# A change to a kernel

A Trainium2 kernel in Tile. Each change is traced through the code before it is run; then its result is given, and at the end why.

## The inputs

From the reference program:

~~~python
D_MODEL = 1024
BATCH = 1
SEQ = 2048
DEPTH = 1
DEC_BATCH = 8
DEC_SEQ = 8
PAST_LEN = 16384
PAGE_SIZE = 128
RET_HEADS = 4
RET_DK = 128
RET_DV = 128
RET_W = RET_HEADS * RET_DV
GDN_HEADS = 4
GDN_DK = 128
GDN_DV = 128
GDN_W = GDN_HEADS * GDN_DV
MIX_W = RET_W + GDN_W
GDN_CONV_CH = 2 * GDN_HEADS * GDN_DK + GDN_HEADS * GDN_DV
CONV_W = 4
CHUNK = 64
D_FF = 4 * D_MODEL
ROPE_BASE = 10000.0
EPS = 1e-6
IN_SIZES = (RET_HEADS * RET_DK, RET_HEADS * RET_DK, RET_W, RET_W, GDN_CONV_CH, GDN_W, GDN_HEADS, GDN_HEADS)
IN_W = 2 * RET_HEADS * RET_DK + 2 * RET_W + GDN_CONV_CH + GDN_W + 2 * GDN_HEADS
kernel_name = "hybrid_retention_gated_delta_step"
_drawn_inputs = setup_inputs
def setup_inputs(seed: int = 0) -> dict:
    key = jax.random.key(seed)
    ks = jax.random.split(key, 20)
    f32 = jnp.float32
    nrm = lambda k, s, sc: jax.random.normal(k, s, f32) * sc
    gain = lambda k, s: 1.0 + 0.02 * jax.random.normal(k, s, f32)
    dt = jnp.exp(jax.random.uniform(ks[17], (DEPTH, GDN_HEADS), f32, np.log(1e-3), np.log(1e-1)))
    return {
        "x_prompt": nrm(ks[0], (BATCH, SEQ, D_MODEL), 1.0),
        "x_sample": nrm(ks[1], (DEC_BATCH, DEC_SEQ, D_MODEL), 1.0),
        "state_ret": nrm(ks[2], (DEPTH, DEC_BATCH, RET_HEADS, RET_DK, RET_DV), 0.05),
        "state_gdn": nrm(ks[3], (DEPTH, DEC_BATCH, GDN_HEADS, GDN_DK, GDN_DV), 0.05),
        "state_conv": nrm(ks[4], (DEPTH, DEC_BATCH, CONV_W - 1, GDN_CONV_CH), 1.0),
        "pre_mix_w": gain(ks[5], (DEPTH, D_MODEL)),
        "w_in": nrm(ks[6], (DEPTH, D_MODEL, IN_W), D_MODEL ** -0.5),
        "conv_w": nrm(ks[7], (DEPTH, CONV_W, GDN_CONV_CH), CONV_W ** -0.5),
        "A_log": jnp.log(jax.random.uniform(ks[8], (DEPTH, GDN_HEADS), f32, 1.0, 16.0)),
        "dt_bias": dt + jnp.log(-jnp.expm1(-dt)),
        "ret_norm_w": gain(ks[9], (DEPTH, RET_DV)),
        "gdn_norm_w": gain(ks[10], (DEPTH, GDN_DV)),
        "w_out": nrm(ks[11], (DEPTH, MIX_W, D_MODEL), MIX_W ** -0.5),
        "post_mix_w": gain(ks[12], (DEPTH, D_MODEL)),
        "pre_mlp_w": gain(ks[13], (DEPTH, D_MODEL)),
        "w_up": nrm(ks[14], (DEPTH, D_MODEL, D_FF), D_MODEL ** -0.5),
        "w_down": nrm(ks[15], (DEPTH, D_FF, D_MODEL), D_FF ** -0.5),
        "post_mlp_w": gain(ks[16], (DEPTH, D_MODEL)),
    }
def setup_inputs(seed=0):
    import zlib
    import numpy as np
    out = dict(_drawn_inputs(seed))
    spreads = {}
    factors = {'ret_norm_w': 48.806,
     'gdn_norm_w': 49.581,
     'post_mix_w': 10.523,
     'pre_mlp_w': 34.263,
     'post_mlp_w': 59.728}
    for name, (base, spread) in spreads.items():
        noise = np.random.default_rng([zlib.crc32(name.encode()), seed]).standard_normal(out[name].shape)
        drawn = base * np.exp(spread * noise) if base else spread * noise
        out[name] = __import__('jax').numpy.asarray(drawn.astype(out[name].dtype))
    for name, factor in factors.items():
        out[name] = (out[name] * factor).astype(out[name].dtype)
    return out
~~~

## The kernel

This version passes the check below. Parts that the changes do not touch are left out, as marked.

~~~python
from contextlib import ExitStack
import numpy as np
import concourse.bass as bass
import concourse.tile as tile
from concourse import mybir
from concourse._compat import with_exitstack
F32 = mybir.dt.float32
F32R = mybir.dt.float32r
AF = mybir.ActivationFunctionType
ALU = mybir.AluOpType
AX = mybir.AxisListType
P = 128
D_MODEL = 1024
T = 512
NC = T // P
NS = 64
NSEQ = 8
LS = 8
H = 4
DK = 128
PAST = 16384
EPS = 1e-6
KT = D_MODEL // P
UNIT = 256
NU = 264
NF = 8
NG = 4
MMB = 3
LEVELS = (16, 32, 64)
SLEVELS = (1, 2, 4)
BB = 16
NB16 = P // BB
_GAMMA = [1.0 - 2.0 ** (-5.0 - h) for h in range(H)]
C_ID = 0
C_U = 128
C_L = 256
C_M = 384
C_BD = C_M + 128 * len(LEVELS)
C_BS = C_BD + 128
C_US = C_BS + 128
C_LS = C_US + NS
C_MS = C_LS + NS
C_BM = C_MS + NS * len(SLEVELS)
C_VD = C_BM + NSEQ
C_ER = C_VD + H
C_VDS = C_ER + H
C_ERS = C_VDS + H
C_END = C_ERS + H
def level_mask(i, s):
    return (i[:, None] // (2 * s) == i[None, :] // (2 * s)) & (i[:, None] // s % 2 == 0) & (i[None, :] // s % 2 == 1)
# ... lines 51 to 75 left out
def rope_table(nb):
    exps = -np.arange(0, DK, 2, dtype=np.float32) / np.float32(DK)
    inv = (10000.0 ** exps.astype(np.float64)).astype(np.float32)
    pos = np.concatenate([np.arange(nb * T, dtype=np.float32), np.tile(np.arange(LS, dtype=np.float32) + np.float32(PAST), NSEQ),
                          np.zeros(P - NS, np.float32)])
    ang = (pos[:, None] * inv[None, :]).astype(np.float32)
    cos, sin = np.cos(ang.astype(np.float64)), np.sin(ang.astype(np.float64))
    t = np.concatenate([cos, -sin, sin], axis=1).astype(np.float32)
    t = t.reshape(-1, P, 3 * (DK // 2))
    return np.ascontiguousarray(t.transpose(1, 0, 2))
class Weave:
    def __init__(self):
        self.t = 0.0
        self.ev = {}
        self.side = []
    def signal(self, key, lat=0.0):
        self.ev[key] = self.t + lat
    def _at(self, w):
        if isinstance(w, str):
            return self.ev.get(w)
        return w
    def spawn(self, gen, wait=0.0):
        self.side.append([wait, gen])
    def _step(self):
        for e in self.side:
# ... lines 101 to 109 left out
    def _skip(self, extra=None):
        ats = [a for a in [self._at(e[0]) for e in self.side] + [extra] if a is not None]
        assert ats, "streams wait on each other"
        self.t = max(self.t, min(ats))
# ... lines 114 to 127 left out
@with_exitstack
def hybrid_kernel(ctx: ExitStack, tc: tile.TileContext, I, O, NB: int, SB: int):
    nc = tc.nc
    PS = bass.MemoryType.PSUM
    NTM = T + NS
    WB = 6
    W = Weave()
    US = 1000.0
    LAT = dict(dve=1.4 * US, small=1.1 * US, act=1.3 * US, conv=9 * US, dma=4.6 * US)
    const = ctx.enter_context(tc.tile_pool(name="const", bufs=1))
    wk = ctx.enter_context(tc.tile_pool(name="wk", bufs=1))
    sm = ctx.enter_context(tc.tile_pool(name="sm", bufs=2))
    mmp = ctx.enter_context(tc.tile_pool(name="mmp", bufs=MMB, space=PS))
    mxp = ctx.enter_context(tc.tile_pool(name="mxp", bufs=8 - MMB, space=PS))
    uid = [0]
    def nm(s):
        uid[0] += 1
        return f"{s}_{uid[0]}"
    def page(shape, tag, dt=F32, bufs=1):
        return wk.tile(shape, dt, tag=tag, name=nm(tag), bufs=bufs)
    def small(shape, tag, dt=F32, bufs=2):
        return sm.tile(shape, dt, tag=tag, name=nm(tag), bufs=bufs)
    def mm():
        return mmp.tile([P, 512], F32, tag="mm", name=nm("mm"))
    def mx():
        return mxp.tile([P, 512], F32, tag="mx", name=nm("mx"))
    def junk():
        return small([P, P], "junk", bufs=1)
    V, A, G = nc.vector, nc.scalar, nc.gpsimd
    def act(out, in_, f, **kw):
        return A.activation(out, in_, f, **kw)
    def stt(out, in0, scalar, in1, op0, op1):
        return V.scalar_tensor_tensor(out=out, in0=in0, scalar=scalar, in1=in1, op0=op0, op1=op1)
    def tt(out, a, b, op, eng=None):
        return (eng or V).tensor_tensor(out=out, in0=a, in1=b, op=op)
    def tsc(out, a, s1, s2, op0, op1=None, eng=None):
        if op1 is None:
            return (eng or V).tensor_scalar(out=out, in0=a, scalar1=s1, scalar2=None, op0=op0)
        return (eng or V).tensor_scalar(out=out, in0=a, scalar1=s1, scalar2=s2, op0=op0, op1=op1)
    def matmul(out, lhsT, rhs, start=True, stop=True):
        n = 1
        for d in rhs.shape[1:]:
            n *= d
        W.t += 0.422 * n if rhs.dtype == F32R else max(213.0, 1.69 * n)
        return tc.keep_in_program_order(nc.tensor.matmul(out, lhsT, rhs, start=start, stop=stop))
    def transpose(out, in_, rows):
        W.t += 109.0
        return tc.keep_in_program_order(nc.tensor.transpose(out, in_, ident[:rows, :rows]))
    cst = const.tile([P, C_END], F32, name="cst")
    nc.sync.dma_start(cst, I["cst"])
    ident = cst[:, C_ID:C_ID + P]
    U = cst[:, C_U:C_U + P]
    L = cst[:, C_L:C_L + P]
# ... lines 181 to 187 left out
    Lr = const.tile([P, P], F32R, name="Lr")
    V.tensor_copy(Lr, L)
    Lsr = const.tile([NS, NS], F32R, name="Lsr")
    V.tensor_copy(Lsr, Ls)
    ones = const.tile([P, P], F32, name="ones")
    V.memset(ones, 1.0)
    mhalf = const.tile([P, 8], F32, name="mhalf")
    V.memset(mhalf, -0.5)
    xs = const.tile([NC * NB16, BB, BB], F32, name="xs")
    V.memset(xs, 0.0)
    for i in range(BB):
        V.memset(xs[:, i, i:i + 1], 1.0)
    vec = const.tile([P, 2 * KT + 2], F32, name="vec")
    nc.sync.dma_start(vec, I["vec"])
    wpre = vec[:, 0:KT]
    nw = const.tile([P, 2], F32, name="nw")
    tsc(nw, vec[:, 2 * KT:2 * KT + 2], 0.5, None, ALU.mult)
    cw = const.tile([P, 12, 4], F32, name="cw")
    nc.sync.dma_start(cw, I["conv_w"])
    tsc(cw, cw, 0.5, None, ALU.mult)
    ad = const.tile([P, 2, H], F32, name="ad")
    nc.sync.dma_start(ad, I["ad"].rearrange("(o a) h -> o a h", o=1).to_broadcast([P, 2, H]))
    negA = const.tile([P, H], F32, name="negA")
    act(negA, ad[:, 0, :], AF.Exp)
    tsc(negA, negA, -1.0, None, ALU.mult)
    dtb = ad[:, 1, :]
    hist = const.tile([P, 12, 3], F32, name="hist")
    V.memset(hist, 0.0)
    scv = const.tile([P, 12, NSEQ, 3], F32, name="scv")
    nc.sync.dma_start(scv, I["state_conv"])
    Sr = const.tile([P, H, P], F32, name="Sr")
    Sg = const.tile([P, H, P], F32, name="Sg")
    V.memset(Sr, 0.0)
    V.memset(Sg, 0.0)
    def rsqrt(out, in_, n):
        tt(out, in_, mhalf[:in_.shape[0], :n], ALU.pow, eng=G)
    v4 = lambda ps: ps.rearrange("p (c d) -> p c d", c=NC)
    bc4 = lambda ap: ap.unsqueeze(1).to_broadcast([P, NC, P])
    per4 = lambda ap: ap.unsqueeze(2).to_broadcast([P, NC, P])
    def load_unit(src, ncol):
        his, los = [], []
        for hf in range(2):
            raw = page([P, 4, NU], "wraw", bufs=3)
            nc.sync.dma_start(raw[:, :, :ncol], src[:, 4 * hf:4 * hf + 4, :])
            for q in range(2):
                hi = page([P, 2, NU], "whi", F32R, bufs=WB)
                lo = page([P, 2, NU], "wlo", F32R, bufs=WB)
                r = raw[:, 2 * q:2 * q + 2, :ncol]
                act(hi[:, :, :ncol], r, AF.Copy)
                tt(lo[:, :, :ncol], r, hi[:, :, :ncol].bitcast(F32), ALU.subtract)
                his.append(hi)
                los.append(lo)
        return (lambda k: his[k // 2][:, k % 2, :]), (lambda k: los[k // 2][:, k % 2, :])
    def gemm_tm(ps, a, wu, c0, rows, ncol, ks=range(KT), first=True, last=True):
        ahi, alo = a
        whi, wlo = wu
        ks = list(ks)
        for n, k in enumerate(ks):
            lh, ll = ahi[:, k, c0:c0 + rows], alo[:, k, c0:c0 + rows]
            matmul(ps, lh, whi(k)[:, :ncol], start=(first and n == 0), stop=False)
            matmul(ps, lh, wlo(k)[:, :ncol], start=False, stop=False)
            matmul(ps, ll, whi(k)[:, :ncol], start=False, stop=(last and n == len(ks) - 1))
            if n % 2 == 1:
                yield
    def gemm_fm(ps, a, wu, m, n0, n1):
        ahi, alo = a
        whi, wlo = wu
        for k in range(KT):
            wh, wl = whi(k)[:, m * P:(m + 1) * P], wlo(k)[:, m * P:(m + 1) * P]
            matmul(ps, wh, ahi[:, k, n0:n1], start=(k == 0), stop=False)
            matmul(ps, wh, alo[:, k, n0:n1], start=False, stop=False)
            matmul(ps, wl, ahi[:, k, n0:n1], start=False, stop=(k == KT - 1))
            yield
    atag = ["qk", "qkT", "pv", "gt", "XX"]
    xtag = ["mt", "Ss", "kv", "ym", "rope"]
    class Block:
        def __init__(self, b):
            self.b = b
            self.samp = b == SB
            self.NT = T + (NS if self.samp else 0)
            self.nt = NC + (1 if self.samp else 0)
            self.tiles = [(t * P, P) for t in range(NC)] + ([(T, NS)] if self.samp else [])
            self.halves = [(0, 256), (256, 576)] if self.samp else [(0, 512)]
            self.split = [(0, 256), (256, self.NT)]
        def x_rows(self, t):
            if t < NC:
                return I["x_prompt"][self.b * T + t * P:self.b * T + (t + 1) * P, :]
            return I["x_sample"]
        def prep(self):
            b, samp, NT = self.b, self.samp, self.NT
            ssq = small([P, 8], "ssq")
            for t, (c0, rows) in enumerate(self.tiles):
                xt = page([P, 4, NU], "wraw", bufs=3)
                xv = xt.rearrange("p a b -> p (a b)")[:rows, :D_MODEL]
                nc.sync.dma_start(xv, self.x_rows(t))
                act(xv, xv, AF.Square, accum_out=ssq[:rows, t:t + 1])
            rstd = small([P, 8], "rstd")
            tsc(rstd[:, :NC], ssq[:, :NC], 1.0 / D_MODEL, EPS, ALU.mult, ALU.add)
            rsqrt(rstd[:, :NC], rstd[:, :NC], NC)
            if samp:
                tsc(rstd[:NS, NC:NC + 1], ssq[:NS, NC:NC + 1], 1.0 / D_MODEL, EPS, ALU.mult, ALU.add)
                rsqrt(rstd[:NS, NC:NC + 1], rstd[:NS, NC:NC + 1], 1)
            yield
            rB = page([P, NTM], "rB")
            pr = mx()
            for t in range(NC):
                dg = small([P, P], "R")
                tsc(dg, ident, rstd[:, t:t + 1], None, ALU.mult)
                matmul(pr[:, t * P:(t + 1) * P], ones, dg)
            act(rB[:, :T], pr, AF.Copy)
            if samp:
                dg = small([P, P], "R")
                tsc(dg[:NS, :NS], ident[:NS, :NS], rstd[:NS, NC:NC + 1], None, ALU.mult)
                pr = mx()
                matmul(pr[:, :NS], ones[:NS, :], dg[:NS, :NS])
                act(rB[:, T:NT], pr[:, :NS], AF.Copy)
            hhi = page([P, KT, NTM], "ahi", F32R)
            hlo = page([P, KT, NTM], "alo", F32R)
            for k in range(KT):
                xk = page([P, 4, NU], "wraw", bufs=3).rearrange("p a b -> p (a b)")
                nc.sync.dma_start(xk[:, :T], I["xpT"][b, k])
                if samp:
                    nc.sync.dma_start(xk[:, T:NT], I["xsT"][k])
                stt(xk[:, :NT], xk[:, :NT], wpre[:, k:k + 1], rB[:, :NT], ALU.mult, ALU.mult)
                act(hhi[:, k, :NT], xk[:, :NT], AF.Copy)
                tt(hlo[:, k, :NT], xk[:, :NT], hhi[:, k, :NT].bitcast(F32), ALU.subtract)
                if k == 3:
                    yield
            self.hT = (hhi, hlo)
            yield
        def key(self, s):
            return f"{s}.{self.b}"
        def put_mix(self, e, ps, c0, n, gi):
            fhi, flo = self.mix
            act(fhi[:, e, c0:c0 + n], ps[:, :n], AF.Copy, scale=nw[:, gi:gi + 1])
            stt(flo[:, e, c0:c0 + n], ps[:, :n], nw[:, gi:gi + 1], fhi[:, e, c0:c0 + n].bitcast(F32), ALU.mult, ALU.subtract)
        def proj_z(self, src, ncol):
            z = page([P, 5, NU], "z", bufs=2)
            wu = load_unit(src, ncol)
            for t, (c0, rows) in enumerate(self.tiles):
                ps = mm()
                yield from gemm_tm(ps[:rows, :ncol], self.hT, wu, c0, rows, ncol)
                V.tensor_copy(z[:rows, t, :ncol], ps[:rows, :ncol])
            self.z = z
        def silu_z(self, z):
            for t, (c0, rows) in enumerate(self.tiles):
                zt = page([P, 3 + T], "raw", bufs=2)[:, :256]
                act(zt[:rows], z[:rows, t, :256], AF.Tanh, scale=0.5)
                stt(z[:rows, t, :256], zt[:rows], 1.0, z[:rows, t, :256], ALU.add, ALU.mult)
        def gate_scalars(self, z):
            samp, nt = self.samp, self.nt
            if samp:
                V.memset(z[NS:, NC, 256:264], 0.0)
            av = z[:, :nt, 256:260].rearrange("p t h -> p h t")
            bv = z[:, :nt, 260:264].rearrange("p t h -> p h t")
            s = lambda tag: small([P, H, 5], tag, bufs=1)[:, :, :nt]
            y, n, e, d = s("gy"), s("gn"), s("ge"), s("gd")
            tt(y, av, dtb.unsqueeze(2).to_broadcast([P, H, nt]), ALU.add)
            stt(n, y, -1.0, y, ALU.mult, ALU.min)
            act(e, n, AF.Exp)
            tsc(d, e, 2.0, None, ALU.add)
# ... lines 349 to 377 left out
            E = small([P, 3, H, NC], "E", bufs=1)
# ... lines 379 to 406 left out
        def conv_channel(self, ct, pss, out, raws):
# ... lines 408 to 423 left out
            if samp:
# ... lines 425 to 432 left out
                stt(out[:, T:NT], th, 1.0, out[:, T:NT], ALU.add, ALU.mult)
        def proj_conv(self, wu, m, ct, out):
            pss = []
            for n0, n1 in self.halves:
                ps = mm()
                yield from gemm_fm(ps[:, :n1 - n0], self.hT, wu, m, n0, n1)
                pss.append(ps)
            raws = small([P, NSEQ, LS + 3], "raws", bufs=1) if self.samp else None
            self.conv_channel(ct, pss, out, raws)
        def gdn_head(self, h, kq, vf, z, zh):
# ... lines 443 to 458 left out
            if samp:
                kts = small([NS, P], "kts", bufs=1)
                pk, pq = mx(), mx()
                for a, pt in ((0, pk), (1, pq)):
                    transpose(pt[:NS, :P], kq[:, a, T:NT], P)
                    act(junk()[:NS], pt[:NS, :P], AF.Square, accum_out=ss[:NS, a, NC:NC + 1])
                V.tensor_copy(kts, pk[:NS, :P])
                V.memset(ss[NS:, :, NC:NC + 1], 1.0)
            rk = small([P, 8], "rk")
            tsc(ss[:, :, :nt], ss[:, :, :nt], EPS, None, ALU.add)
            rsqrt(rk[:, :nt], ss[:, 0, :nt], nt)
            rin, cc, nce, eq = (small([P, 8], x) for x in ("rin", "cc", "nce", "eq"))
            tt(rin[:, :nt], rk[:, :nt], ss[:, 0, :nt], ALU.mult)
            tt(cc[:, :nt], rk[:, :nt], rk[:, :nt], ALU.mult)
            tt(cc[:, :nt], cc[:, :nt], beta[:, h, :nt], ALU.mult)
            tsc(nce[:, :NC], E[:, 0, h, :], -1.0, None, ALU.mult)
            tsc(eq[:, :nt], ss[:, 1, :nt], EPS * DK, None, ALU.mult)
            ec = small([P, NC], "ec")
            tt(ec, E[:, 1, h, :], cc[:, :NC], ALU.mult)
            tt(kt, kt, per4(ec), ALU.mult, eng=G)
            ps = mx()
            for i in range(2):
                matmul(ps, Lr, r[:, i, :], start=(i == 0), stop=(i == 1))
            Dm = page([P, NC, P], "D")
            act(Dm.rearrange("p c i -> p (c i)"), ps, AF.Exp)
            for c in range(NC):
                stt(Dm[:, c], Dm[:, c], cc[:, c:c + 1], U, ALU.mult, ALU.mult)
            yield LAT["dve"]
            mt = page([P, NC, 2, P], "mt")
            for cp in range(0, NC, 2):
                pm = mx().rearrange("p (c a i) -> p c a i", c=2, a=2)
                for c in (cp, cp + 1):
                    matmul(pm[:, c - cp], kq[:, 0, c * P:(c + 1) * P], kq[:, :, c * P:(c + 1) * P])
                tt(mt[:, cp:cp + 2], pm, Dm[:, cp:cp + 2].unsqueeze(2).to_broadcast([P, 2, 2, P]), ALU.mult)
            ym = page([P, 2, NC, P], "ym")
            Y, ms = ym[:, 0], ym[:, 1]
            tt(ms, mt[:, :, 0, :], bc4(bs), ALU.mult)
            cm = small([P, NC, BB], "cm", bufs=1)
            V.tensor_reduce(out=cm, in_=ms.rearrange("p c (b i) -> p c i b", b=NB16), axis=AX.X, op=ALU.add)
            wp = page([P, 2, BB, BB], "D")
            w32, pr = wp[:NC * NB16, 0], wp[:NC * NB16, 1]
            for c in range(NC):
                nc.sync.dma_start(w32[NB16 * c:NB16 * (c + 1)].rearrange("b j i -> b (j i)"), cm[:, c, :])
            for i in range(1, BB):
                prv = pr.rearrange("p a b -> p (a b)")[:, :i * i].rearrange("p (a b) -> p a b", a=i)
                tt(prv, xs[:, :i, :i], w32[:, :i, i].unsqueeze(1).to_broadcast([NC * NB16, i, i]), ALU.mult)
                V.tensor_reduce(out=xs[:, :i, i], in_=prv, axis=AX.X, op=ALU.add)
            xs2 = pr
            V.tensor_copy(xs2, xs.rearrange("p c r -> p r c"))
            xc = small([P, 2, NC, BB], "xc", bufs=1)
            for a, src in ((0, xs2), (1, xs)):
                for c in range(NC):
                    nc.sync.dma_start(xc[:, a, c, :], src[NB16 * c:NB16 * (c + 1)].rearrange("b j i -> b (j i)"))
            XX = page([P, 2, NC, P], "XX")
            X, XT = XX[:, 0], XX[:, 1]
            for a in range(2):
                tt(XX[:, a].rearrange("p c (b i) -> p c b i", b=NB16), xc[:, a].unsqueeze(2).to_broadcast([P, NC, NB16, BB]),
                   bd.rearrange("p (b i) -> p b i", b=NB16).unsqueeze(1).to_broadcast([P, NC, NB16, BB]), ALU.mult,
                   eng=(V, G)[a])
            pv = mx()
            for c in range(NC):
                transpose(pv[:, c * P:(c + 1) * P], vf[:, c * P:(c + 1) * P], P)
            tt(vr, v4(pv), per4(rin[:, :NC]), ALU.mult)
            if samp:
                W.spawn(self.gdn_sample(h, kq, vf, z[:, :, zh * P:(zh + 1) * P], kts, rin, cc, eq),
                        self.key(f"s{h - 1}") if h else W.t + LAT["dve"])
            yield 18 * US
            for n, s in enumerate(LEVELS):
                last = n == len(LEVELS) - 1
                tt(ms, mt[:, :, 0, :], bc4(mask[n]), ALU.mult, eng=G)
                if n == 0:
                    yield LAT["dve"]
                py = v4(mx())
                for c in range(NC):
                    matmul(py[:, c], ms[:, c], X[:, c])
                act(Y, py, AF.Copy)
                yield LAT["act"]
                if not last:
                    px = v4(mx())
                    for c in range(NC):
                        matmul(px[:, c], XT[:, c], Y[:, c])
                    tt(X, X, px, ALU.subtract)
                pt = v4(mx())
                for c in range(NC):
                    matmul(pt[:, c], Y[:, c], XT[:, c])
                tt(XT, XT, pt, ALU.subtract)
                yield LAT["dve"]
            S = Sg[:, h, :]
            og = page([P, NC, P], "og")
            so = small([P, 8], "so")
            for c in range(NC):
# ... lines 550 to 553 left out
                R = small([P, P], "R")
# ... lines 555 to 584 left out
        def gdn_sample(self, h, kq, vf, zs, kts, rin, cc, eq):
# ... lines 586 to 615 left out
            R = vr
# ... lines 617 to 664 left out
            W.signal(self.key(f"s{H + h}"), LAT["dve"])
        def sample_state(self, kts, vn, Ss, dst, etot=None, decay=None):
            for hf in range(2):
                ve = page([P, 3 + T], "raw", bufs=2)[:NS, :4 * P].rearrange("p (s e) -> p s e", s=4)
# ... lines 669 to 681 left out
        def proj_ret(self, h):
            samp, rt = self.samp, self.rt
            qk = page([P, NC, 2, P], "qk")
            qks = small([NS, 2, P], "qks", bufs=1) if samp else None
            wu = load_unit(I["w_ret"][h, 0], UNIT)
            for t, (c0, rows) in enumerate(self.tiles):
                ps = mm()
                yield from gemm_tm(ps[:rows, :UNIT], self.hT, wu, c0, rows, UNIT)
                dst = qk[:, t] if t < NC else qks
                pq = ps[:rows, :UNIT].rearrange("p (a u d) -> p a u d", a=2, u=2)
                cosv = rt[:rows, t, 0:64].unsqueeze(1).to_broadcast([rows, 4, 64])
                tmp = small([P, 2, 2, DK // 2], "rtmp")[:rows]
                tt(dst.rearrange("p a (u d) -> p (a u) d", u=2), ps[:rows, :UNIT].rearrange("p (a d) -> p a d", a=4), cosv, ALU.mult)
                for u in range(2):
                    tt(tmp[:, :, u, :], pq[:, :, 1 - u, :],
                       rt[:rows, t, 64 + u * 64:64 + (u + 1) * 64].unsqueeze(1).to_broadcast([rows, 2, 64]), ALU.mult)
                tt(dst, dst, tmp.rearrange("p a u d -> p a (u d)"), ALU.add)
            pv = page([P, 2, NC, P], "pv")
            vd = pv[:, 1]
            gt = page([P, 2, NC, P], "gt")
            vds = small([NS, 2, P], "vds", bufs=1) if samp else None
            gths = small([P, P], "junk", bufs=1)[:NS] if samp else None
            wu = load_unit(I["w_ret"][h, 1], UNIT)
            for t, (c0, rows) in enumerate(self.tiles):
                ps = mm()
                yield from gemm_tm(ps[:rows, :UNIT], self.hT, wu, c0, rows, UNIT)
                if t < NC:
                    act(vd[:, t], ps[:, :P], AF.Copy, scale=cst[:, C_VD + h:C_VD + h + 1])
                    act(gt[:, 1, t], ps[:, P:UNIT], AF.Tanh, scale=0.5)
                    stt(gt[:, 0, t], gt[:, 1, t], 1.0, ps[:, P:UNIT], ALU.add, ALU.mult)
                else:
                    act(vds[:, 0], ps[:NS, :P], AF.Copy, scale=cst[:NS, C_VDS + h:C_VDS + h + 1])
                    act(gths, ps[:NS, P:UNIT], AF.Tanh, scale=0.5)
                    stt(vds[:, 1], gths, 1.0, ps[:NS, P:UNIT], ALU.add, ALU.mult)
            W.spawn(self.ret_head(h, qk, pv, gt), W.t + LAT["act"])
            if samp:
                W.spawn(self.ret_sample(h, qks, vds), self.key(f"s{H + h}"))
        def ret_head(self, h, qk, pv, gt):
            PT, vd = pv[:, 0], pv[:, 1]
            qkT = page([P, NC, 2, P], "qkT")
            for cp in range(0, NC, 2):
                pt = mx()
                for c in (cp, cp + 1):
                    for a in range(2):
                        o = ((c - cp) * 2 + a) * P
                        transpose(pt[:, o:o + P], qk[:, c, a], P)
                act(qkT[:, cp:cp + 2].rearrange("p c a i -> p (c a i)"), pt, AF.Copy)
            yield LAT["act"]
            gam = _GAMMA[h]
            pp = mx()
            for c in range(NC):
                matmul(pp[:, c * P:(c + 1) * P], qkT[:, c, 1], qkT[:, c, 0])
            tt(PT, v4(pp), bc4(U), ALU.mult)
            yield LAT["dve"]
            S = Sr[:, h, :]
            og = gt[:, 1]
            so = small([P, 8], "sor")
            for c in range(NC):
                pS = mx()
                matmul(pS[:, :P], qk[:, c, 1], vd[:, c])
                matmul(pS[:, P:2 * P], PT[:, c], vd[:, c])
                matmul(pS[:, 2 * P:3 * P], qkT[:, c, 0], S)
                stt(S, S, float(gam ** P), pS[:, :P], ALU.mult, ALU.add)
                act(og[:, c], pS[:, P:2 * P], AF.Copy, scale=float(gam ** -P))
                tt(og[:, c], og[:, c], pS[:, 2 * P:3 * P], ALU.add)
                act(junk(), og[:, c], AF.Square, accum_out=so[:, c:c + 1])
                if c < NC - 1:
                    yield LAT["small"]
            if self.b == NB - 1:
                nc.gpsimd.dma_start(O["ret_p"][:, h, :], S)
            stt(so[:, :NC], so[:, :NC], 1.0 / DK, cst[:, C_ER + h:C_ER + h + 1].to_broadcast([P, NC]), ALU.mult, ALU.add)
            rsqrt(so[:, :NC], so[:, :NC], NC)
            for c in range(NC):
                stt(og[:, c], og[:, c], so[:, c:c + 1], gt[:, 0, c], ALU.mult, ALU.mult)
            yield 3.2 * US
            po = mx()
            for c in range(NC):
                transpose(po[:, c * P:(c + 1) * P], og[:, c], P)
            self.put_mix(h, po, 0, T, 0)
            W.signal(self.key(f"e{h}"), LAT["dve"])
        def ret_sample(self, h, qks, vds):
            gam = _GAMMA[h]
            s = lambda shp, tag: small(shp, tag, bufs=1)
            Ss = page([P, NSEQ, P], "Ss")
            nc.sync.dma_start(Ss, I["state_ret"][h])
            pt = mx()
            for a in range(2):
                transpose(pt[:, a * NS:(a + 1) * NS], qks[:, a], NS)
            qT = s([P, 2, NS], "kSs")
            act(qT.rearrange("p a i -> p (a i)"), pt[:, :2 * NS], AF.Copy)
            yield LAT["small"]
            pp = mx()
            matmul(pp[:NS, :NS], qT[:, 1], qT[:, 0])
            PTs = s([NS, NS], "Xs")
            stt(PTs, pp[:NS, :NS], float(gam ** -LS), Us, ALU.mult, ALU.mult)
            pq = mx()
            for i in range(NSEQ):
                matmul(pq[:, i * LS:(i + 1) * LS], Ss[:, i, :], qT[:, 0, i * LS:(i + 1) * LS])
            qS = qT[:, 0]
            act(qS, pq[:, :NS], AF.Copy)
            yield LAT["small"]
            p1 = mx()
            transpose(p1[:NS, :P], qS, P)
            ogs = s([NS, P], "ogs")
            act(ogs, p1[:NS, :P], AF.Copy)
            p2 = mx()
            matmul(p2[:NS, :P], PTs, vds[:, 0])
            tt(ogs, ogs, p2[:NS, :P], ALU.add)
            sos = s([NS, 1], "sos")
            act(junk()[:NS], ogs, AF.Square, accum_out=sos)
            stt(sos, sos, 1.0 / DK, cst[:NS, C_ERS + h:C_ERS + h + 1], ALU.mult, ALU.add)
            rsqrt(sos, sos, 1)
            stt(ogs, ogs, sos, vds[:, 1], ALU.mult, ALU.mult)
            yield from self.sample_state(qks[:, 1], vds[:, 0], Ss, O["ret_s"][h], decay=float(gam ** LS))
            po = mx()
            transpose(po[:, :NS], ogs, NS)
            self.put_mix(h, po, T, NS, 0)
            W.signal(self.key(f"s{h}"), LAT["dve"])
        def mixer(self):
            b, samp = self.b, self.samp
            rt = page([P, 5, 192], "rope")
            nc.sync.dma_start(rt[:, :NC, :], I["rope"][:, b * NC:(b + 1) * NC, :])
            if samp:
                nc.sync.dma_start(rt[:, NC, :], I["rope"][:, NB * NC, :])
            self.rt = rt
            self.mix = (page([P, NF, NTM], "fhi", F32R), page([P, NF, NTM], "flo", F32R))
            def qk(h):
                kq = page([P, 2, NTM], "kq")
                wu = load_unit(I["w_qk"][h], UNIT)
                yield from self.proj_conv(wu, 1, H + h, kq[:, 0, :])
                yield from self.proj_conv(wu, 0, h, kq[:, 1, :])
                self.kq = kq
            def vv(p):
                wv = load_unit(I["w_v"][p], UNIT)
                self.vf = []
                for m in range(2):
                    vf = page([P, NTM], "vf", bufs=2)
                    yield from self.proj_conv(wv, m, 2 * H + 2 * p + m, vf)
                    self.vf.append(vf)
            def start(h):
                W.spawn(self.gdn_head(h, self.kq, self.vf[h % 2], self.z, h % 2), W.t + LAT["conv"])
            def done(*keys):
                for k in keys:
                    if samp or k[0] != "s":
                        yield self.key(k)
            yield from self.proj_z(I["w_z"][0], NU)
            W.spawn(self.gate_scalars(self.z), W.t)
            yield from qk(0)
            yield from vv(0)
            yield self.key("sc")
            start(0)
            yield from self.proj_ret(0)
            yield from done("gq0", "s4")
            yield from qk(1)
            start(1)
            yield from done("e0", "s0")
            yield from self.proj_ret(1)
            yield from self.proj_z(I["w_z2"], UNIT)
            self.silu_z(self.z)
            yield from done("gq1", "s5")
            yield from qk(2)
            yield from vv(1)
            start(2)
            yield from done("e1", "s1")
            yield from self.proj_ret(2)
            yield from done("gq2", "s6")
            yield from qk(3)
            start(3)
            yield from done("e2", "s2")
            yield from self.proj_ret(3)
        def out_proj(self):
            tiles, nt, samp = self.tiles, self.nt, self.samp
            wB = []
            for n, src in enumerate(("post_mix_w", "pre_mlp_w")):
                w = page([P, 5, NU], "z", bufs=2)
                w = w.rearrange("p a b -> p (a b)")[:, :D_MODEL]
                nc.sync.dma_start(w, I[src].to_broadcast([P, D_MODEL]))
                wB.append(w)
            m = []
            sq = small([P, 5, 4], "sq")
            order = [0, 1, 4, 5, 2, 6, 3, 7]
            def evac(ps, t, rows, u):
                jk = small([P, 2, 2, DK // 2], "rtmp").rearrange("p a b c -> p (a b c)")
                act(jk[:rows], ps[:rows, :UNIT], AF.Square, accum_out=sq[:rows, t, u:u + 1])
                V.tensor_copy(m[t][:rows, u * UNIT:(u + 1) * UNIT], ps[:rows, :UNIT])
            for e in order[:6]:
                yield self.key(f"e{e}")
                if samp:
                    yield self.key(f"s{e}")
            for u in range(4):
                wu = load_unit(I["w_out"][u], UNIT)
                held = []
                if u == 0:
                    for t, (c0, rows) in enumerate(tiles[:MMB]):
                        ps = mm()
                        yield from gemm_tm(ps[:rows, :UNIT], self.mix, wu, c0, rows, UNIT, ks=order[:6], last=False)
                        held.append(ps)
                    for e in order[6:]:
                        yield self.key(f"e{e}")
                        if samp:
                            yield self.key(f"s{e}")
                    m += [page([P, D_MODEL], atag[t]) for t in range(nt)]
                for t, (c0, rows) in enumerate(tiles):
                    if t < len(held):
                        ps = held[t]
                        yield from gemm_tm(ps[:rows, :UNIT], self.mix, wu, c0, rows, UNIT, ks=order[6:], first=False)
                    else:
                        ps = mm()
                        yield from gemm_tm(ps[:rows, :UNIT], self.mix, wu, c0, rows, UNIT, ks=order)
                    evac(ps, t, rows, u)
                    if u == 3:
                        self.norm2(t, m[t], sq, wB)
# ... lines 894 to 926 left out
        def mlp(self, nxt):
            tiles, nt = self.tiles, self.nt
            acc = None
            for g in range(NG):
                fhi = page([P, NF, NTM], "fhi", F32R)
                flo = page([P, NF, NTM], "flo", F32R)
                def up(wu, u, mi, n0, n1):
                    f, w = 2 * u + mi, n1 - n0
                    ps = mm()
                    yield from gemm_fm(ps[:, :w], self.h2, wu, mi, n0, n1)
                    r = page([P, 3 + T], "raw", bufs=2)
                    act(r[:, :w], ps[:, :w], AF.Relu)
                    act(fhi[:, f, n0:n1], r[:, :w], AF.Square)
                    tt(r[:, :w], r[:, :w], r[:, :w], ALU.mult, eng=G)
                    tt(flo[:, f, n0:n1], r[:, :w], fhi[:, f, n0:n1].bitcast(F32), ALU.subtract)
# ... lines 942 to 953 left out
                if acc is None:
                    acc = [page([P, D_MODEL], atag[t]) for t in range(nt)]
                last = g == NG - 1
                if last and nxt:
                    pp = nxt.prep()
                for u in range(4):
                    wu = load_unit(I["w_down"][g, u], UNIT)
                    for t, (c0, rows) in enumerate(tiles):
                        ps = mm()
                        yield from gemm_tm(ps[:rows, :UNIT], (fhi, flo), wu, c0, rows, UNIT)
                        av = acc[t][:rows, u * UNIT:(u + 1) * UNIT]
                        if g == 0:
                            V.tensor_copy(av, ps[:rows, :UNIT])
                        else:
                            tt(av, av, ps[:rows, :UNIT], ALU.add)
                        if last and u == 3:
                            self.finish(t, acc[t])
                    if last and nxt and u < 3:
                        next(pp)
        def finish(self, t, acc):
            c0, rows = self.tiles[t]
            if t == 0:
                self.w3 = page([P, 2 * NTM], "kq")[:, :D_MODEL]
                nc.sync.dma_start(self.w3, I["post_mlp_w"].to_broadcast([P, D_MODEL]))
            r = small([P, 2], "r3")
            for hf in range(2):
                jk = page([P, 3 + T], "raw", bufs=2)
                act(jk[:rows, :T], acc[:rows, hf * T:(hf + 1) * T], AF.Square, accum_out=r[:rows, hf:hf + 1])
            tt(r[:rows, 0:1], r[:rows, 0:1], r[:rows, 1:2], ALU.add)
            tsc(r[:rows, 0:1], r[:rows, 0:1], 1.0 / D_MODEL, EPS, ALU.mult, ALU.add)
            rsqrt(r[:rows, 0:1], r[:rows, 0:1], 1)
            av = acc[:rows]
            stt(av, av, r[:rows, 0:1], self.w3[:rows], ALU.mult, ALU.mult)
            tt(av, av, self.x1[t][:rows], ALU.add)
            if t < NC:
                nc.gpsimd.dma_start(O["y_p"][self.b * T + t * P:self.b * T + (t + 1) * P, :], av)
            else:
                nc.gpsimd.dma_start(O["y_s"], av)
    def main():
        blocks = [Block(b) for b in range(NB)]
        for _ in blocks[0].prep():
            pass
        for n, blk in enumerate(blocks):
            yield from blk.mixer()
            yield from blk.out_proj()
            yield from blk.mlp(blocks[n + 1] if n + 1 < NB else None)
            if blk.samp:
                nc.gpsimd.dma_start(O["conv_s"], scv)
    W.run(main())
    nc.gpsimd.dma_start(O["conv_p"], hist)
def layouts(inputs):
    f = lambda a: np.ascontiguousarray(np.asarray(a))
    x = f(inputs["x_prompt"])[0]
    nb = x.shape[0] // T
# ... lines 1008 to 1010 left out
    xs = f(inputs["x_sample"]).reshape(NS, D_MODEL)
# ... lines 1012 to 1036 left out
    return a, nb
def out_shapes(nb):
    return {
        "y_p": (nb * T, D_MODEL), "y_s": (NS, D_MODEL),
        "ret_p": (P, H, P), "gdn_p": (P, H, P), "conv_p": (P, 12, 3),
        "ret_s": (H, P, NSEQ, P), "gdn_s": (H, P, NSEQ, P), "conv_s": (P, 12, NSEQ, 3),
    }
def unlayout(r, nb):
    f = np.ascontiguousarray
    return (
# ... lines 1047 to 1055 left out
def build(nc, arrays, nb, sb):
    I = {k: nc.dram_tensor(f"in_{k}", v.shape, F32, kind="ExternalInput").ap() for k, v in arrays.items()}
    O = {k: nc.dram_tensor(f"out_{k}", s, F32, kind="ExternalOutput").ap() for k, s in out_shapes(nb).items()}
    with tile.TileContext(nc) as tc:
        hybrid_kernel(tc, I, O, nb, sb)
def kernel(**inputs):
    import concourse.bacc as bacc
    from concourse.bass_utils import run_bass_kernel_spmd
    arrays, nb = layouts(inputs)
    nc = bacc.Bacc("TRN2", target_bir_lowering=False, num_devices=1)
    build(nc, arrays, nb, 1 % nb)
    r = run_bass_kernel_spmd(nc, [{f"in_{k}": v for k, v in arrays.items()}], core_ids=[0])
    return unlayout({k: r.results[0][f"out_{k}"] for k in out_shapes(nb)}, nb)
~~~

## The check

Each version is built for the chip and then run in the instruction-level simulator with its race detector on. The run must end, and the outputs must be finite and agree with the reference within bounds. A version can fail by a data race, a semaphore race, a deadlock, NaN or inf, wrong values, a read of memory that it has not written, or a refusal by the build. The simulator fills memory that was never written with NaN and refuses most reads of bytes that still belong to an earlier tile. Tile gives a tile its slot at its first write; tiles of one tag take their slots in the order in which the code first writes them, while other ready work may be reordered; a deadlock over slots is found when the kernel is built.

## Change 1, to the kernel above

~~~diff
--- before.py
+++ after.py
@@ -30,6 +30,8 @@
 SLEVELS = (1, 2, 4)
 BB = 16
 NB16 = P // BB
+HB = BB // 2
+XW = BB * BB + BB
 _GAMMA = [1.0 - 2.0 ** (-5.0 - h) for h in range(H)]
 C_ID = 0
 C_U = 128
@@ -131,9 +133,10 @@
     PS = bass.MemoryType.PSUM
     NTM = T + NS
     WB = 6
+    RB = 5
     W = Weave()
     US = 1000.0
-    LAT = dict(dve=1.4 * US, small=1.1 * US, act=1.3 * US, conv=9 * US, dma=4.6 * US)
+    LAT = dict(dve=1.4 * US, small=1.1 * US, act=1.3 * US, conv=9 * US, inv=19 * US)
     const = ctx.enter_context(tc.tile_pool(name="const", bufs=1))
     wk = ctx.enter_context(tc.tile_pool(name="wk", bufs=1))
     sm = ctx.enter_context(tc.tile_pool(name="sm", bufs=2))
@@ -193,8 +196,9 @@
     V.memset(ones, 1.0)
     mhalf = const.tile([P, 8], F32, name="mhalf")
     V.memset(mhalf, -0.5)
-    xs = const.tile([NC * NB16, BB, BB], F32, name="xs")
-    V.memset(xs, 0.0)
+    xf = const.tile([NC * NB16, XW], F32, name="xf")
+    V.memset(xf, 0.0)
+    xs = xf[:, :BB * BB].rearrange("p (c r) -> p c r", c=BB)
     for i in range(BB):
         V.memset(xs[:, i, i:i + 1], 1.0)
     vec = const.tile([P, 2 * KT + 2], F32, name="vec")
@@ -226,17 +230,16 @@
     per4 = lambda ap: ap.unsqueeze(2).to_broadcast([P, NC, P])
     def load_unit(src, ncol):
         his, los = [], []
-        for hf in range(2):
-            raw = page([P, 4, NU], "wraw", bufs=3)
-            nc.sync.dma_start(raw[:, :, :ncol], src[:, 4 * hf:4 * hf + 4, :])
-            for q in range(2):
-                hi = page([P, 2, NU], "whi", F32R, bufs=WB)
-                lo = page([P, 2, NU], "wlo", F32R, bufs=WB)
-                r = raw[:, 2 * q:2 * q + 2, :ncol]
-                act(hi[:, :, :ncol], r, AF.Copy)
-                tt(lo[:, :, :ncol], r, hi[:, :, :ncol].bitcast(F32), ALU.subtract)
-                his.append(hi)
-                los.append(lo)
+        for q in range(4):
+            raw = page([P, 2, NU], "wraw", bufs=RB)
+            nc.sync.dma_start(raw[:, :, :ncol], src[:, 2 * q:2 * q + 2, :])
+            hi = page([P, 2, NU], "whi", F32R, bufs=WB)
+            lo = page([P, 2, NU], "wlo", F32R, bufs=WB)
+            r = raw[:, :, :ncol]
+            act(hi[:, :, :ncol], r, AF.Copy)
+            tt(lo[:, :, :ncol], r, hi[:, :, :ncol].bitcast(F32), ALU.subtract)
+            his.append(hi)
+            los.append(lo)
         return (lambda k: his[k // 2][:, k % 2, :]), (lambda k: los[k // 2][:, k % 2, :])
     def gemm_tm(ps, a, wu, c0, rows, ncol, ks=range(KT), first=True, last=True):
         ahi, alo = a
@@ -275,12 +278,16 @@
             return I["x_sample"]
         def prep(self):
             b, samp, NT = self.b, self.samp, self.NT
-            ssq = small([P, 8], "ssq")
+            ssh, ssq = small([P, 2, 8], "ssh"), small([P, 8], "ssq")
             for t, (c0, rows) in enumerate(self.tiles):
-                xt = page([P, 4, NU], "wraw", bufs=3)
-                xv = xt.rearrange("p a b -> p (a b)")[:rows, :D_MODEL]
-                nc.sync.dma_start(xv, self.x_rows(t))
-                act(xv, xv, AF.Square, accum_out=ssq[:rows, t:t + 1])
+                for hf in range(2):
+                    xt = page([P, 2, NU], "wraw", bufs=RB)
+                    xv = xt.rearrange("p a b -> p (a b)")[:rows, :T]
+                    nc.sync.dma_start(xv, self.x_rows(t)[:, hf * T:(hf + 1) * T])
+                    act(xv, xv, AF.Square, accum_out=ssh[:rows, hf, t:t + 1])
+            tt(ssq[:, :NC], ssh[:, 0, :NC], ssh[:, 1, :NC], ALU.add)
+            if samp:
+                tt(ssq[:NS, NC:NC + 1], ssh[:NS, 0, NC:NC + 1], ssh[:NS, 1, NC:NC + 1], ALU.add)
             rstd = small([P, 8], "rstd")
             tsc(rstd[:, :NC], ssq[:, :NC], 1.0 / D_MODEL, EPS, ALU.mult, ALU.add)
             rsqrt(rstd[:, :NC], rstd[:, :NC], NC)
@@ -304,13 +311,17 @@
             hhi = page([P, KT, NTM], "ahi", F32R)
             hlo = page([P, KT, NTM], "alo", F32R)
             for k in range(KT):
-                xk = page([P, 4, NU], "wraw", bufs=3).rearrange("p a b -> p (a b)")
+                xk = page([P, 2, NU], "wraw", bufs=RB).rearrange("p a b -> p (a b)")
                 nc.sync.dma_start(xk[:, :T], I["xpT"][b, k])
+                parts = [(xk[:, :T], 0, T)]
                 if samp:
-                    nc.sync.dma_start(xk[:, T:NT], I["xsT"][k])
-                stt(xk[:, :NT], xk[:, :NT], wpre[:, k:k + 1], rB[:, :NT], ALU.mult, ALU.mult)
-                act(hhi[:, k, :NT], xk[:, :NT], AF.Copy)
-                tt(hlo[:, k, :NT], xk[:, :NT], hhi[:, k, :NT].bitcast(F32), ALU.subtract)
+                    xq = small([P, NS], "xq")
+                    nc.sync.dma_start(xq, I["xsT"][k])
+                    parts.append((xq, T, NT))
+                for xv, n0, n1 in parts:
+                    stt(xv, xv, wpre[:, k:k + 1], rB[:, n0:n1], ALU.mult, ALU.mult)
+                    act(hhi[:, k, n0:n1], xv, AF.Copy)
+                    tt(hlo[:, k, n0:n1], xv, hhi[:, k, n0:n1].bitcast(F32), ALU.subtract)
                 if k == 3:
                     yield
             self.hT = (hhi, hlo)
@@ -321,14 +332,14 @@
             fhi, flo = self.mix
             act(fhi[:, e, c0:c0 + n], ps[:, :n], AF.Copy, scale=nw[:, gi:gi + 1])
             stt(flo[:, e, c0:c0 + n], ps[:, :n], nw[:, gi:gi + 1], fhi[:, e, c0:c0 + n].bitcast(F32), ALU.mult, ALU.subtract)
-        def proj_z(self, src, ncol):
+        def proj_z(self, p, src, ncol):
             z = page([P, 5, NU], "z", bufs=2)
             wu = load_unit(src, ncol)
             for t, (c0, rows) in enumerate(self.tiles):
                 ps = mm()
                 yield from gemm_tm(ps[:rows, :ncol], self.hT, wu, c0, rows, ncol)
                 V.tensor_copy(z[:rows, t, :ncol], ps[:rows, :ncol])
-            self.z = z
+            self.z[p] = z
         def silu_z(self, z):
             for t, (c0, rows) in enumerate(self.tiles):
                 zt = page([P, 3 + T], "raw", bufs=2)[:, :256]
@@ -479,7 +490,9 @@
             ps = mx()
             for i in range(2):
                 matmul(ps, Lr, r[:, i, :], start=(i == 0), stop=(i == 1))
-            Dm = page([P, NC, P], "D")
+            XX = page([P, 2, NC, P], "XX")
+            X, XT = XX[:, 0], XX[:, 1]
+            Dm = X
             act(Dm.rearrange("p c i -> p (c i)"), ps, AF.Exp)
             for c in range(NC):
                 stt(Dm[:, c], Dm[:, c], cc[:, c:c + 1], U, ALU.mult, ALU.mult)
@@ -493,24 +506,36 @@
             ym = page([P, 2, NC, P], "ym")
             Y, ms = ym[:, 0], ym[:, 1]
             tt(ms, mt[:, :, 0, :], bc4(bs), ALU.mult)
-            cm = small([P, NC, BB], "cm", bufs=1)
+            yf = Y.rearrange("p c d -> p (c d)")
+            cm = yf[:, :NC * BB].rearrange("p (c i) -> p c i", c=NC)
             V.tensor_reduce(out=cm, in_=ms.rearrange("p c (b i) -> p c i b", b=NB16), axis=AX.X, op=ALU.add)
-            wp = page([P, 2, BB, BB], "D")
-            w32, pr = wp[:NC * NB16, 0], wp[:NC * NB16, 1]
+            nb = NC * NB16
+            xtf = XT.rearrange("p c d -> p (c d)")[:nb]
+            wf = xtf[:, :XW]
+            w32, xs2 = (xtf[:, :BB * BB].rearrange("p (j i) -> p j i", j=BB) for _ in range(2))
+            pr = X.rearrange("p c d -> p (c d)")[:nb]
             for c in range(NC):
                 nc.sync.dma_start(w32[NB16 * c:NB16 * (c + 1)].rearrange("b j i -> b (j i)"), cm[:, c, :])
-            for i in range(1, BB):
-                prv = pr.rearrange("p a b -> p (a b)")[:, :i * i].rearrange("p (a b) -> p a b", a=i)
-                tt(prv, xs[:, :i, :i], w32[:, :i, i].unsqueeze(1).to_broadcast([NC * NB16, i, i]), ALU.mult)
-                V.tensor_reduce(out=xs[:, :i, i], in_=prv, axis=AX.X, op=ALU.add)
-            xs2 = pr
+            two = lambda ap: ap.rearrange("p (u x) -> p u x", u=2)[:, :, :HB * BB].rearrange("p u (c r) -> p u c r", c=HB)
+            xu, wu = two(xf), two(wf)
+            for i in range(1, HB):
+                prv = pr[:, :2 * i * i].rearrange("p (u a b) -> p u a b", u=2, a=i)
+                tt(prv, xu[:, :, :i, :i], wu[:, :, :i, i].unsqueeze(2).to_broadcast([nb, 2, i, i]), ALU.mult)
+                V.tensor_reduce(out=xu[:, :, :i, i], in_=prv, axis=AX.X, op=ALU.add)
+            cube = [nb, HB, HB, HB]
+            prv = pr.rearrange("p (a b c) -> p a b c", a=HB, b=HB)
+            yt = xtf[:, XW:XW + HB * HB].rearrange("p (a b) -> p a b", a=HB)
+            tt(prv, xs[:, :HB, :HB].unsqueeze(2).to_broadcast(cube),
+               w32[:, :HB, HB:].rearrange("p j r -> p r j").unsqueeze(1).to_broadcast(cube), ALU.mult)
+            V.tensor_reduce(out=yt, in_=prv, axis=AX.X, op=ALU.add)
+            tt(prv, yt.unsqueeze(2).to_broadcast(cube),
+               xs[:, HB:, HB:].rearrange("p q r -> p r q").unsqueeze(1).to_broadcast(cube), ALU.mult)
+            V.tensor_reduce(out=xs[:, :HB, HB:], in_=prv, axis=AX.X, op=ALU.add)
             V.tensor_copy(xs2, xs.rearrange("p c r -> p r c"))
-            xc = small([P, 2, NC, BB], "xc", bufs=1)
+            xc = yf[:, NC * BB:3 * NC * BB].rearrange("p (a c i) -> p a c i", a=2, c=NC)
             for a, src in ((0, xs2), (1, xs)):
                 for c in range(NC):
                     nc.sync.dma_start(xc[:, a, c, :], src[NB16 * c:NB16 * (c + 1)].rearrange("b j i -> b (j i)"))
-            XX = page([P, 2, NC, P], "XX")
-            X, XT = XX[:, 0], XX[:, 1]
             for a in range(2):
                 tt(XX[:, a].rearrange("p c (b i) -> p c b i", b=NB16), xc[:, a].unsqueeze(2).to_broadcast([P, NC, NB16, BB]),
                    bd.rearrange("p (b i) -> p b i", b=NB16).unsqueeze(1).to_broadcast([P, NC, NB16, BB]), ALU.mult,
@@ -519,10 +544,11 @@
             for c in range(NC):
                 transpose(pv[:, c * P:(c + 1) * P], vf[:, c * P:(c + 1) * P], P)
             tt(vr, v4(pv), per4(rin[:, :NC]), ALU.mult)
+            W.signal(self.key(f"vq{h}"))
             if samp:
-                W.spawn(self.gdn_sample(h, kq, vf, z[:, :, zh * P:(zh + 1) * P], kts, rin, cc, eq),
-                        self.key(f"s{h - 1}") if h else W.t + LAT["dve"])
-            yield 18 * US
+                self.gs[h] = (kq, vf, z[:, :, zh * P:(zh + 1) * P], kts, rin, cc, eq)
+                W.signal(self.key(f"g{h}"), LAT["dve"])
+            yield LAT["inv"]
             for n, s in enumerate(LEVELS):
                 last = n == len(LEVELS) - 1
                 tt(ms, mt[:, :, 0, :], bc4(mask[n]), ALU.mult, eng=G)
@@ -715,7 +741,8 @@
                     stt(vds[:, 1], gths, 1.0, ps[:NS, P:UNIT], ALU.add, ALU.mult)
             W.spawn(self.ret_head(h, qk, pv, gt), W.t + LAT["act"])
             if samp:
-                W.spawn(self.ret_sample(h, qks, vds), self.key(f"s{H + h}"))
+                self.rs[h] = (qks, vds)
+                W.signal(self.key(f"r{h}"), LAT["dve"])
         def ret_head(self, h, qk, pv, gt):
             PT, vd = pv[:, 0], pv[:, 1]
             qkT = page([P, NC, 2, P], "qkT")
@@ -806,47 +833,55 @@
             self.rt = rt
             self.mix = (page([P, NF, NTM], "fhi", F32R), page([P, NF, NTM], "flo", F32R))
             def qk(h):
-                kq = page([P, 2, NTM], "kq")
+                kq = page([P, 2, NTM], "kq", bufs=2)
                 wu = load_unit(I["w_qk"][h], UNIT)
                 yield from self.proj_conv(wu, 1, H + h, kq[:, 0, :])
                 yield from self.proj_conv(wu, 0, h, kq[:, 1, :])
-                self.kq = kq
+                self.kq[h] = kq
+                W.signal(self.key(f"k{h}"), LAT["conv"])
             def vv(p):
                 wv = load_unit(I["w_v"][p], UNIT)
-                self.vf = []
                 for m in range(2):
                     vf = page([P, NTM], "vf", bufs=2)
                     yield from self.proj_conv(wv, m, 2 * H + 2 * p + m, vf)
-                    self.vf.append(vf)
-            def start(h):
-                W.spawn(self.gdn_head(h, self.kq, self.vf[h % 2], self.z, h % 2), W.t + LAT["conv"])
+                    self.vf[2 * p + m] = vf
+                W.signal(self.key(f"v{p}"), 0.0)
             def done(*keys):
                 for k in keys:
-                    if samp or k[0] != "s":
+                    if samp or k[0] != "s" or k == "sc":
                         yield self.key(k)
-            yield from self.proj_z(I["w_z"][0], NU)
-            W.spawn(self.gate_scalars(self.z), W.t)
+            def gdn():
+                for h in range(H):
+                    yield from done("sc", f"k{h}", f"v{h // 2}")
+                    yield from self.gdn_head(h, self.kq[h], self.vf[h], self.z[h // 2], h % 2)
+            def sample():
+                for h in range(H):
+                    yield self.key(f"g{h}")
+                    yield from self.gdn_sample(h, *self.gs[h])
+                    yield self.key(f"r{h}")
+                    yield from self.ret_sample(h, *self.rs[h])
+            self.kq, self.vf, self.z, self.gs, self.rs = {}, {}, {}, {}, {}
+            W.spawn(gdn())
+            if samp:
+                W.spawn(sample())
+            yield from self.proj_z(0, I["w_z"][0], NU)
+            W.spawn(self.gate_scalars(self.z[0]), W.t)
             yield from qk(0)
             yield from vv(0)
-            yield self.key("sc")
-            start(0)
             yield from self.proj_ret(0)
-            yield from done("gq0", "s4")
             yield from qk(1)
-            start(1)
             yield from done("e0", "s0")
             yield from self.proj_ret(1)
-            yield from self.proj_z(I["w_z2"], UNIT)
-            self.silu_z(self.z)
+            yield from done("gq0", "s4")
+            yield from qk(2)
+            yield from self.proj_z(1, I["w_z2"], UNIT)
+            self.silu_z(self.z[1])
+            yield from done("vq1", "s5")
+            yield from vv(1)
             yield from done("gq1", "s5")
-            yield from qk(2)
-            yield from vv(1)
-            start(2)
+            yield from qk(3)
             yield from done("e1", "s1")
             yield from self.proj_ret(2)
-            yield from done("gq2", "s6")
-            yield from qk(3)
-            start(3)
             yield from done("e2", "s2")
             yield from self.proj_ret(3)
         def out_proj(self):
@@ -973,7 +1008,7 @@
         def finish(self, t, acc):
             c0, rows = self.tiles[t]
             if t == 0:
-                self.w3 = page([P, 2 * NTM], "kq")[:, :D_MODEL]
+                self.w3 = page([P, 2 * NTM], "kq", bufs=2)[:, :D_MODEL]
                 nc.sync.dma_start(self.w3, I["post_mlp_w"].to_broadcast([P, D_MODEL]))
             r = small([P, 2], "r3")
             for hf in range(2):
~~~

### Trace

1. The hunks, in order.
- New constants: HB = 8, XW = 272, RB = 5. `LAT` loses `dma` and gains `inv`.
- `xs` becomes a view of the first 256 columns of `xf` [32, 272].
- `load_unit`: "wraw" goes from three [P, 4, NU] slots to five [P, 2, NU] slots, with one raw per hi/lo pair.
- `prep`: squares by halves into `ssh`; sample columns go to a new small tile `xq`.
- `proj_z`: results are kept by index.
- `gdn_head`: tag "D" goes; `Dm`, `pr`, `w32`, `xs2`, `yt` live in `XX`, and `cm`, `xc` in the `Y` half of `ym`. The 16-wide inverse is split into 8-blocks. New signals are `vq`, `g`.
- `proj_ret` signals `r{h}`. `mixer` runs one GDN stream and one sample stream; "kq" has two slots, and the waits are reordered.
- `finish` takes "kq" with two slots.

2. `load_unit`. `raw[:, :, :ncol]` is loaded from `src[:, 2 * q:2 * q + 2, :]`; q = 0, 1, 3 give k 0-1, 2-3 and 6-7. Pair q holds k = 2q and 2q+1, which is what `his[k // 2][:, k % 2, :]` reads. Each raw is fully consumed by its `act` and `tt`, so the sixth raw waits only on code written earlier. "whi" and "wlo" keep six slots and four tiles per unit.

3. `prep`, squares. `xv` is 512 of 528 columns. Halves 0:512 and 512:1024 accumulate into `ssh[:rows, hf, t:t + 1]`. The sum covers columns 0-3 on all rows, and column 4 on 64 rows only. Is any part of `ssh` read unwritten? Columns 0-3 are written for 128 rows by t = 0..3, and column 4 for 64 rows by t = 4. `rstd` then reads exactly those entries of `ssq`. Closed.

4. `prep`, scaling. `parts` is (0, 512), plus (512, 576) from `xq` [128, 64] in the sample block. `rB[:, T:NT]` is written earlier, under the same `samp`. `hhi` and `hlo` get every column up to NT for each k. The three `yield`s still match the three `next(pp)` calls at u = 0, 1, 2.

5. The paired view. `two(xf)` cuts 272 columns into 136 + 136 and takes 128 of each as 8 by 16. For u = 1, element (c, r) is 136 + 16c + r, which is row 8 + c, column 8 + r of the 16 by 16 matrix. At i = 1, `wu[:, 1, 0, 1]` is element 137, row 8 column 9. At i = 7 the largest W index is 136 + 96 + 7 = 239, and the largest write in `xu` is the same. Is the tail 256-271 of `wf`, which no DMA writes, ever read? The slices stop at 239, so no.

6. The small recurrence. `prv` [32, 2, i, i] holds X[a, b]·W[b, i], and the reduction over b writes X[a, i], for each diagonal 8-block. Its size is 2, 32 and 98 elements at i = 1, 4 and 7, inside the 512 of `pr`. Operands are a partition dim and three free dims, the rank that `mt[:, cp:cp + 2]` already uses on the same engine. All SBUF inputs start at partition 0, so the two-input quadrant rule of the Trainium skill's VectorE page is not touched.

7. The off-diagonal block. The old recurrence solves X = I + XW, so X12 = X11·W12·X22 is needed. The first cube is `xs[a, c]` times `w32[c, 8 + b]`, reduced over c: `yt[a, b]` = X11·W12. The second is `yt[a, c]` times `xs[8 + c, 8 + b]`, reduced over c: X11·W12·X22. The product fills `xs[:, :HB, HB:]`. The order is right, and 8·8·8 = 512 fits `pr` exactly. `yt` sits at 272..335 of 512 columns, clear of `w32`. The lower-left block remains zero from `V.memset(xf, 0.0)`, and the diagonal stays one from the loop after it; neither is written again in later heads.

8. Shared memory. Does `xs2`, the same bytes as `w32`, destroy W too early? Its only write, `V.tensor_copy(xs2, ...)`, follows the last read of `w32` in the first cube. Is `Dm` in X overwritten while `mt` is being formed? Both `mt` products precede the first `tt(prv, ...)`, and Tile's access history orders the overlap. `xc` occupies `yf` columns 64-191 and `cm` 0-63, with `ms` in the other half. The DMAs from `xs2` end before `XT` is rewritten, since that write reads the `xc` they filled. `Y` is next written by `act(Y, py, AF.Copy)`, after the products that read `xc`, and Tile's access history orders that overlap too. A later hidden use of old `Dm` that depends on `wp` would have met a deadlock over the "D" slot in the passing code.

9. Waits between streams. Can every key be reached? `gdn()` waits on sc, k0 and v0: k0 and v0 come from main before its first `done`, and sc from `gate_scalars`, which main spawns before that. Head 0 gives g0; main's `proj_ret(0)` gives r0; the sample stream then gives s4 and s0. Main waits for e0, s0, then gq0, s4, which need nothing later from main. vq1 needs k1 and v0, both past; s5 needs g1 and the finished `ret_sample(0)`. v1 and k2 then release head 2, and k3 follows gq1. `sc` passes `done` in blocks without samples through `or k == "sc"`. No cycle appears among the keys.

10. Slots under the new order. `kq` 2 replaces `kq` 0 after gq0 and s4, and `kq` 3 replaces `kq` 1 after gq1 and s5. `vf` 2 and 3 follow vq1 and s5; s4 was already met, so head 0, head 1 and their samples have transposed theirs. `z` 1 takes the second slot. `w3` in `finish` comes after all heads. XX and ym have one slot, and heads are now strictly one after another. `qk`, `pv`, `gt`, `qks` and `vds` keep their e/s waits.

11. `kts` has one slot. Head 1 may start without an explicit wait on s4. Is `kts` 1 first written while `gdn_sample(0)` still has reads to issue? g0 is signalled before `yield LAT["inv"]`, 19 us, with three levels and four chunks still to come in head 0. Nothing but g0 precedes `gdn_sample(0)` in its stream. Head 1 starts only after all of head 0, so the sample stream has that span to finish. Head 2 is held by s5 through v1. Head 3 has the same margin over `gdn_sample(2)` as head 1. An overrun would also only delay one copy of `kts`, which nothing in head 1's own chain reads. The margin rests on modelled time (`_step` and `run` are left out), so this step closes as unlikely rather than impossible.

12. Space per partition. wraw falls 12672 to 10560 and kq grows 4608; the printed users of D free 2048; `cm` and `xc` free 768; `ssh`, `xq` and `xf` add about 704. Net is about +384 bytes; the total cannot be formed.

13. Left out, and not guessed at: `gdn_head` in part, `gdn_sample`, `norm2`, `h2_split`, and any use there of "wraw", "D" or `LAT["dma"]`.

14. Weighing. The algebra, views and first writes all close. The riskiest new access is the reuse of `XX` as `Dm`, `w32`, `xs2` and products; it closes with `V.tensor_copy(xs2, xs.rearrange("p c r -> p r c"))` coming after the last read of `w32`. What remains is the slot margin of step 11 and the unseen lines. The forecast is a pass.

Verdict before the run: it passes the check (chance of passing: 79 in 100).

### Result

The version passed the check.

## Why change 1 passed

A near version was refused by the build:

~~~text
ValueError: Not enough space for pool "sm" with 15.9375 kb per partition, max_allocated=0 in MemoryType.SB. There was 15.3125 kb per partition left
  Pool allocated at kernel.py:142
  line 1100, in kernel: build(nc, arrays, nb, 1 % nb)
  line 1094, in build: hybrid_kernel(tc, I, O, nb, sb)
~~~

From that version to this one:

~~~diff
--- before.py
+++ after.py
@@ -507,5 +507,6 @@
             Y, ms = ym[:, 0], ym[:, 1]
             tt(ms, mt[:, :, 0, :], bc4(bs), ALU.mult)
-            cm = small([P, NC, BB], "cm", bufs=1)
+            yf = Y.rearrange("p c d -> p (c d)")
+            cm = yf[:, :NC * BB].rearrange("p (c i) -> p c i", c=NC)
             V.tensor_reduce(out=cm, in_=ms.rearrange("p c (b i) -> p c i b", b=NB16), axis=AX.X, op=ALU.add)
             nb = NC * NB16
@@ -524,5 +525,5 @@
             cube = [nb, HB, HB, HB]
             prv = pr.rearrange("p (a b c) -> p a b c", a=HB, b=HB)
-            yt = small([nb, HB, HB], "yt", bufs=1)
+            yt = xtf[:, XW:XW + HB * HB].rearrange("p (a b) -> p a b", a=HB)
             tt(prv, xs[:, :HB, :HB].unsqueeze(2).to_broadcast(cube),
                w32[:, :HB, HB:].rearrange("p j r -> p r j").unsqueeze(1).to_broadcast(cube), ALU.mult)
@@ -532,5 +533,5 @@
             V.tensor_reduce(out=xs[:, :HB, HB:], in_=prv, axis=AX.X, op=ALU.add)
             V.tensor_copy(xs2, xs.rearrange("p c r -> p r c"))
-            xc = small([P, 2, NC, BB], "xc", bufs=1)
+            xc = yf[:, NC * BB:3 * NC * BB].rearrange("p (a c i) -> p a c i", a=2, c=NC)
             for a, src in ((0, xs2), (1, xs)):
                 for c in range(NC):
~~~

The place most likely to break is SBUF space. "kq" now has two slots, which adds 4608 bytes per partition, and `ssh`, `xq` and the tail of `xf` add 704. Smaller "wraw" slots return 2112, and the end of tag "D" returns 2048 if no line left out uses it.

The near version's message gives the rule: pool "sm" needed 15.9375 kb and 15.3125 kb was left, a shortfall of 640 bytes. The differing lines are `cm = small(...)` (256 bytes), `yt = small(...)` (256) and `xc = small(...)` (512), 1024 bytes in all. Placed in `yf` and `xtf` they cost "sm" nothing, so 384 bytes remain by this count.

The placement must also be safe. `cm` takes `yf` columns 0 to 63 and `xc` 64 to 191, while `ms` is the other half of `ym`. `Y` is next written by `act(Y, py, AF.Copy)`, after the products that read `xc`. `yt` takes `xtf` columns 272 to 335, beyond the 272 of `wf`. The shared `w32`/`xs2` bytes hold because `V.tensor_copy(xs2, ...)` follows the last read of `w32`.

On a chip. No chip run of this version is shown, and a pass in the simulator leaves that open.

The trace in hindsight. The forecast was right. Step 8 decided safety, but one of its reasons is false: the write of `XT` reads `xc[:, 1]`, which the DMAs from `xs` fill, while the DMAs from `xs2` fill `xc[:, 0]`. That write is held behind the `xs2` DMAs because Tile tracks the shared bytes of `xtf`. Step 12's net of 384 bytes recounts correctly, but it left space open, and the result settles that: the pool fits.

Step 11 errs in "An overrun would also only delay one copy of `kts`": `V.tensor_copy(kts, pk[:NS, :P])` also holds `pk`, one of the five "mx" PSUM slots, so the release of that slot would wait as well.

Step 11 rested on modelled time with `_step` and `run` left out; the pass settles that doubt for the built order. Step 13's doubt about unseen uses of the old tags is settled too. The block algebra of step 7 is confirmed by the agreeing outputs.

To carry over. When a change doubles a tag's slots and adds small tiles, add up the bytes per partition. Where scratch is moved into a live tile to pay for it, check column ranges and the next write of that tile.
